# A change to a kernel

A Trainium2 kernel in raw Bass. Each change is traced through the code before it is run; then its result is given, and at the end why.

## The inputs

From the reference program:

~~~python
D_MODEL = 1024
BATCH = 1
SEQ = 256
DEPTH = 2
D_FF = 2816
CHUNK = 128
A_GROUPS = 8
A_GROUP_DIM = 128
A_WIDTH = A_GROUPS * A_GROUP_DIM
B_HEAD_DIM = 64
B_WIDTH = D_MODEL
B_HEADS = B_WIDTH // B_HEAD_DIM
DECAY_LORA = 64
AAA_LORA = 64
MV_LORA = 32
GATE_WIDTH = 2 * D_MODEL
SHIFT_WIDTH_FIRST = 3 * B_WIDTH + DECAY_LORA + AAA_LORA
SHIFT_WIDTH_REST = SHIFT_WIDTH_FIRST + MV_LORA
IN_WIDTH_FIRST = GATE_WIDTH + 2 * A_WIDTH + SHIFT_WIDTH_FIRST
IN_WIDTH_REST = GATE_WIDTH + 2 * A_WIDTH + SHIFT_WIDTH_REST
NORM_EPS = 1e-6
LN_EPS = 1e-5
GN_EPS = 64e-5
_first_inputs = first_inputs
_narrow_inputs = first_inputs
GRID_W = 64
CTX_LEN = 256
N_MIXERS = 3
HEAD_DIM = 64
ROPE_BASE = 10000.0
ROPE_PAIRS_PER_AXIS = HEAD_DIM // 4
Q_BLOCK = 128
NEG_INF = -1e30
DIFF_HEADS = D_MODEL // (2 * HEAD_DIM)
NA_HEADS = D_MODEL // HEAD_DIM
NA_KH_MAX = 8
NA_KW = 16
SWA_HEADS = D_MODEL // HEAD_DIM
SWA_KV_HEADS = SWA_HEADS // 4
SWA_WINDOW = 128
CONV_W = 3
def setup_inputs(seed=0):
    out = dict(first_inputs(seed))
    for name, value in second_inputs(seed + 1).items():
        if name != "x":
            out[name + "_2"] = value
    return out
def setup_inputs(seed=0):
    import zlib
    import numpy as np
    out = dict(_drawn_inputs(seed))
    spreads = {}
    factors = {'ada_b_2': 2.918,
     'norm_mix_2': 5.543,
     'ffn_conv_b_2': 7.887,
     'a_subln_2': 5.155,
     'b_rpb_2': 4.207}
    for name, (base, spread) in spreads.items():
        noise = np.random.default_rng([zlib.crc32(name.encode()), seed]).standard_normal(out[name].shape)
        drawn = base * np.exp(spread * noise) if base else spread * noise
        out[name] = __import__('jax').numpy.asarray(drawn.astype(out[name].dtype))
    for name, factor in factors.items():
        out[name] = (out[name] * factor).astype(out[name].dtype)
    return out
~~~

## The kernel

This version passes the check below. Parts that the changes do not touch are left out, as marked.

~~~python
from contextlib import ExitStack, contextmanager
import numpy as np
import concourse.bass as bass
from concourse import mybir
F32 = mybir.dt.float32
F32R = mybir.dt.float32r
ACT = mybir.ActivationFunctionType
ALU = mybir.AluOpType
AX = mybir.AxisListType
P = 128
D = 1024
T = 256
NT = T // P
KT = D // P
F = 2816
FT = F // P
LORA = 64
MV = 32
CHUNK = 64
HEADS = 16
HD = 64
# ... lines 22 to 26 left out
DECAY = float(np.exp(np.float32(-0.5)))
LAM_INIT = 0.2
SCALE = 0.125
C_ID, C_TRI, C_TRIX, C_TRIU, C_ONE = 0, 128, 256, 384, 512
C_GRAM = 640
C_LEVEL = C_GRAM + 256
# ... lines 33 to 39 stand in the diff
    row, col = a[:, None], a[None, :]
    same = row // CHUNK == col // CHUNK
    i, j = a[:, None] % CHUNK, np.arange(CHUNK)[None, :]
    out = np.zeros((P, NCONST), np.float32)
    out[:, C_ID:C_ID + P] = row == col
    out[:, C_TRI:C_TRI + P] = ((row <= col) & same) * np.float32(-DECAY)
# ... lines 46 to 48 left out
    out[:, C_GRAM:C_GRAM + 256] = np.concatenate([i < j, i <= j, i < j, i <= j], 1)
    for n in range(6):
        m = (i >> (n + 1) == j >> (n + 1)) & (i >> n & 1 == 1) & (j >> n & 1 == 0)
        if n:
            out[:, C_LEVEL + CHUNK * (n - 1):C_LEVEL + CHUNK * n] = m | (i == j)
# ... lines 54 to 60 stand in the diff
def rope_constants():
    t = np.arange(T)
    inv = (np.float32(10000.0) ** (-np.arange(16, dtype=np.float32) / np.float32(16))).astype(np.float32)
    ar = (t // 64).astype(np.float32)[:, None] * inv
    ac = (t % 64).astype(np.float32)[:, None] * inv
    cos = np.concatenate([np.cos(ar), np.cos(ar), np.cos(ac), np.cos(ac)], 1)
# ... lines 67 to 79 left out
NCOL = G_SUB + 1
def stream_plan():
    plan, at = {}, 0
# ... lines 83 to 117 left out
Q_PART, K_PART, V_PART = range(3)
# ... lines 119 to 125 left out
    for j, (s, part, half) in enumerate(order):
# ... lines 127 to 131 left out
        self.eng, self.sems = eng, sems
        self.base, self.local, self.i, self.per = {}, {}, None, {}
    def next(self, view, k=1):
        if self.i is None:
            self.base[view] = self.base.get(view, 0) + k
            return self.base[view]
        self.local[view] = self.local.get(view, 0) + k
        return self.i * self.per[view] + (self.base.get(view, 0) + self.local[view])
# ... lines 140 to 148 left out
def build(nc, wstream, wada, vecs, cols, consts, x_in, ctx_in, mus, lora, lort, wst, convw, cc, lam,
          toe, rope, out, mod_scr, vfirst_scr):
    ctx = ExitStack()
    with ctx:
# ... lines 153 to 168 left out
        X = sb("X", [P, NT, D])
        HA_hi, HA_lo = sb("HA_hi", [P, KT, T], F32R), sb("HA_lo", [P, KT, T], F32R)
        K_ = sb("K_", [P, NCONST])
        COL = sb("COL", [P, NCOL])
        SS = sb("SS", [P, 32])
        RS = sb("RS", [P, 32])
# ... lines 175 to 177 left out
        GAM = sb("GAM", [P, 32])
        MODC = sb("MODC", [P, 2, 4, KT, 2])
        MODS = sb("MODS", [P, 2, 2, KT, 2])
        CB = sb("CB", [P, KT, 32])
        GT = sb("GT", [P, 2, 2, 2, KT])
# ... lines 183 to 192 left out
        R, K, V = ar("R", 0, [P, NT, D]), ar("K", 8, [P, NT, D]), ar("V", 16, [P, NT, D])
        KK, AA = ar("KK", 24, [P, NT, D]), ar("AA", 32, [P, NT, D])
        T1 = ar("T1", 40, [P, NT, D])
        LOR = ar("LOR", 48, [P, NT, 160])
        LORT = ar("LORT", 50, [P, 3, T])
        WA = ar("WA", 56, [P, 2, D])
        MU = ar("MU", 72, [P, SHIFT[1]])
        PREV = ar("PREV", 85, [P, 2, NT, 512])
        DIF = ar("DIF", 40, [P, NT, 512])
        ADAS = ar("ADAS", 89, [P, 2, 512])
        EX = ar("EX", 56, [P, 2, D])
        BP = ar("BP", 72, [P, NT, D])
# ... lines 205 to 210 left out
        S_SUM, S = ar("S_SUM", 49, [P, 4, CHUNK]), ar("S", 50, [P, 2, 4, CHUNK])
# ... lines 212 to 217 left out
        QTX, QTC = ar("QTX", 8, [P, KT, T]), ar("QTC", 16, [P, KT, T])
# ... lines 219 to 236 left out
        ACC = [ctx.enter_context(nc.psum_tensor(f"ACC{i}", [P, NT, 512], F32)) for i in range(2)]
        TPP = ctx.enter_context(nc.psum_tensor("TP", [P, 2, 512], F32))
        TP = [TPP[:, i, :] for i in range(2)]
        MM = ctx.enter_context(nc.psum_tensor("MM", [P, 2, 512], F32))
        M = [MM[:, i, :] for i in range(2)]
        A4 = [ACC[0][:, 0, :], ACC[0][:, 1, :], ACC[1][:, 0, :], ACC[1][:, 1, :]]
        MIXED, MOD_BANK = A4[0], A4[1]
        SUM_BANK = (M[0], M[0], MOD_BANK)
        STATE = M[1][:, CHUNK * 4:CHUNK * 8]
        LEFT = (MIXED, M[1], M[1], M[1])
        INV = (ACC[1], TPP)
# ... lines 248 to 254 stand in the diff
                 "mu_land", "mu_rest", "lora_tanh", "lora_tr", "sig_ready", "vsig_ready", "asig_ready",
                 "gn_done", "r_done", "bonus_ready", "merge_done", "res_ready", "x_half", "sq_ready", "sq_free", "diag_ready", "norm_ready",
                 "rb_ready", "rs_pre", "cw_land", "rope_land", "exp_ready",
                 "exp_used", "param_land", "v_stored", "vf_land", "gam_ready", "turned_ready", "abt_ready",
# ... lines 259 to 266 left out
        sem = {n: ctx.enter_context(nc.semaphore(n)) for n in names}
        block = ctx.enter_context(nc.Block())
        column_table = cols
        def row(v):
            return vecs[v:v + 1, :].broadcast_to([P, D])
        def whole(t):
            return t[:, :, :].rearrange("p t n -> p (t n)")
        def heads(t):
            return t[:, :, :].rearrange("p t (h d) -> p (t h) d", d=HD)
        def shifted(l, n):
# ... lines 277 to 279 left out
            half = (n - 1) % 2
# ... lines 281 to 283 left out
        CHUNKS = (slice(0, CHUNK), slice(CHUNK, 2 * CHUNK))
        def side(ch, n):
            return CHUNKS[ch ^ n % 2]
        def place(n, at=0):
# ... lines 288 to 317 left out
        def _(eng):
            x_rows = x_in.rearrange("a (t p) d -> p (a t) d", p=P)
            for u, name in enumerate(("x_land", "x_rest")):
                half = slice(512 * u, 512 * u + 512)
                eng.dma_start(X[:, :, half], x_rows[:, :, half]).then_inc(sem[name], 16)
                eng.dma_start(raw[:, u, :], wstream[u]).then_inc(sem[f"land{u}"], 16)
            def narrow(l):
                for u in low_rank_units(l):
                    eng.wait_ge(sem["lo_ready"], u + 1 - RAW)
                    eng.dma_start(raw[:, u % RAW, 0:unit_width(u)], wstream[u][:, 0:unit_width(u)]) \
                        .then_inc(sem[f"land{u % RAW}"], 16)
            def stream(a, b):
                for u in range(a, a + a % RAW):
                    eng.wait_ge(sem["lo_ready"], u + 1 - RAW)
                    eng.dma_start(raw[:, u % RAW, :], wstream[u]).then_inc(sem[f"land{u % RAW}"], 16)
                with eng.Fori((a + 1) // RAW, b // RAW) as i:
                    for s in range(RAW):
                        eng.wait_ge(sem["lo_ready"], i * RAW + (s + 1 - RAW))
                        eng.dma_start(raw[:, s, :], wstream[bass.ds(i * RAW + s, 1), :, :]
                                      .rearrange("a p n -> p (a n)")).then_inc(sem[f"land{s}"], 16)
                for u in range(b // RAW * RAW, b):
                    eng.wait_ge(sem["lo_ready"], u + 1 - RAW)
                    eng.dma_start(raw[:, u % RAW, :], wstream[u]).then_inc(sem[f"land{u % RAW}"], 16)
            landed = [0] * ADA_SLOTS
            def modulation(l):
# ... lines 343 to 349 stand in the diff
                    if n < ADA_SLOTS:
                        eng.wait_ge(sem["unit_done"], PB_END[l] - SPLIT + n // 2 + 1)
                    else:
                        eng.wait_ge(sem["ada_used"], ADA_UNITS * l + n + 1 - ADA_SLOTS)
                    parts = ada_parts(n)
                    for k in range(parts):
                        if parts > 1:
                            before = (n if k else n - 1) % ADA_SLOTS
                            eng.wait_ge(sem[f"ada_land{before}"], landed[before])
# ... lines 359 to 372 left out
            for n in range(3, 16):
                eng.wait_ge(sem["bias_free"], n - 2)
# ... lines 375 to 382 left out
        def _(pe):
# ... lines 384 to 388 left out
            def mm(*a, **k):
                return pe.matmul(*a, skip_group_check=True, **k)
            def unit_wide(h_hi, h_lo, part, width=512, tiles=NT, mid=None, fresh=False):
                ready = c.next("lo_ready")
                pe.wait_ge(sem["hi_ready"], ready)
# ... lines 394 to 411 left out
                    pe.wait_ge(sem["lo_ready"], ready)
# ... lines 413 to 421 left out
                    pe.wait_ge(sem["lo_ready"], ready)
# ... lines 423 to 430 left out
                pe.wait_ge(sem["hi_ready"], ready)
# ... lines 432 to 449 left out
                pe.wait_ge(sem["lo_ready"], ready)
# ... lines 451 to 473 left out
                            pe.wait_ge(sem["lo_ready"], c.next("lo_ready"))
# ... lines 475 to 501 left out
                    pe.wait_ge(sem["lo_ready"], c.next("lo_ready"))
# ... lines 503 to 511 left out
                    pe.wait_ge(sem["lo_ready"], c.next("lo_ready"))
# ... lines 513 to 531 left out
            def turn(src, n, dst=None, k0=0):
                pe.wait_ge(sem[f"tp_free{st['tp'] % 2}"], c.next(f"tp_free{st['tp'] % 2}"))
                bank = TP[st["tp"] % 2]
# ... lines 535 to 589 left out
            def mixer(l):
# ... lines 591 to 597 left out
                pe.wait_ge(sem[f"tp_free{st['tp'] % 2}"], c.next(f"tp_free{st['tp'] % 2}"))
                bank = TP[st["tp"] % 2]
                for t in range(NT):
                    last = pe.transpose(bank[:, P * t:P * t + P], LOR[:, t, 0:P], ident())
                if l:
                    for t in range(NT):
                        last = pe.transpose(bank[0:MV, T + P * t:T + P * t + P], LOR[:, t, P:P + MV], ident())
                last.then_inc(sem["tp_ready"], 1)
                st["tp"] += 1
                for j in range(2):
# ... lines 608 to 648 stand in the diff
                for p in range(4):
                    turned_keys(0, p)
                for i in range(4):
# ... lines 652 to 658 left out
                if l:
                    pe.transpose(M[0][0:CHUNK, 0:P], GT[:, :, :, :, :].rearrange("p l w s k -> p (l w s k)"),
                                 ident()).then_inc(sem["gt_ready"], 1)
# ... lines 662 to 667 left out
                for t in range(NT):
                    pe.wait_ge(sem[f"acc_free{st['b'] % 2}"], c.next(f"acc_free{st['b'] % 2}"))
# ... lines 670 to 672 left out
                    last.then_inc(sem["acc_ready"], 1)
# ... lines 674 to 681 left out
            def mod_units(l, a, b):
                for n in range(a, b):
                    group, k = divmod(n, 8)
                    if k == 0 and group:
                        pe.wait_ge(sem["ada_copied"], 3 * l + group)
                    pe.wait_ge(sem[f"ada_land{n % ADA_SLOTS}"], c.next(f"ada_land{n % ADA_SLOTS}", 16 * ada_parts(n)))
                    for j in range(4):
                        last = mm(MOD_BANK[32 * j:32 * j + 32, :], CB[:, k, :],
                                  ADW[:, ada_slot(l, n), 512 * j:512 * j + 512], start=k == 0, stop=k == 7)
                    last.then_inc(sem["ada_used"], 1)
            def gate_products():
                bank = st["b"] % 2
                pe.wait_ge(sem[f"acc_free{bank}"], c.next(f"acc_free{bank}"))
                pe.wait_ge(sem["lo_ready"], c.next("lo_ready"))
# ... lines 696 to 702 left out
            def mod_sums(l, group):
                pe.wait_ge(sem["ada_copied"], 3 * l + group + 1)
                bank = SUM_BANK[group]
                for f in range(4):
                    at = 32 * group + 8 * f
                    last = mm(bank[:, at:at + 8], ADAS[:, group % 2, P * f:P * f + P],
                              K_[:, C_SEL:C_SEL + 8], start=True, stop=True)
                last.then_inc(sem["ada_sum"], 1)
            def turned_keys(i, p):
                g, t = divmod(i, 2)
                for n, src in enumerate((KK, R, AA, K)):
# ... lines 714 to 719 stand in the diff
                    for b in range(2):
                        at = 256 * (p % 2) + P * b
                        for tok in CHUNKS:
                            for hb, of in enumerate(CHUNKS):
                                last = mm(KEYS[2 * pair + hb][tok, at:at + P].rearrange("p (a n) -> p a n", a=2),
# ... lines 725 to 756 left out
            def final_inverse():
                for n in range(8):
                    for ch in range(2):
                        across = CHUNKS[1 - ch]
                        last = mm(FINAL[n % 2][side(ch, n), place(n)], TM[across, n, :], XX[across, n, 1, :],
                                  start=True, stop=True)
                    if n >= 6:
# ... lines 764 to 770 stand in the diff
                    last = mm(MIXED[side(ch, n), place(n)], LGX[i % 2][CHUNKS[ch], n, CHUNK:2 * CHUNK],
                              V[CHUNKS[ch], t, head(g, n)], start=n < 2, stop=first)
                if first:
                    last.then_inc(sem["pp_ready"], 1)
            def chain_keys(i, ch):
                g, t = divmod(i, 2)
                q, rows = 2 * t + ch, CHUNKS[ch]
# ... lines 778 to 794 left out
            def chain_solve(l, i, ch):
                q, rows = 2 * (i % 2) + ch, CHUNKS[ch]
# ... lines 797 to 799 left out
                for n in range(8):
                    half = side(ch, n)
# ... lines 802 to 804 left out
            def chain_state(i, ch):
                g, t = divmod(i, 2)
                rows = CHUNKS[ch]
# ... lines 808 to 815 left out
            def chain_output(i, ch):
                g, t = divmod(i, 2)
                q, rows = 2 * t + ch, CHUNKS[ch]
# ... lines 819 to 821 left out
                for n in range(8):
                    last = mm(M[0][side(ch, n), place(n)], LGX[i % 2][rows, n, 0:CHUNK], U[rows, 1 - n % 2, n // 2, :],
                              start=False, stop=True)
                last.then_inc(sem["y_ready"], 1)
                st["y"] += 1
            def wkv_call(l, i):
# ... lines 828 to 833 stand in the diff
                units("pairs")
# ... lines 835 to 840 stand in the diff
                    if h == 0:
                        units("halves")
# ... lines 843 to 863 left out
                if i == 0:
                    pe.wait_ge(sem["exp_ready"], 6 * l + 6)
                    mod_sums(l, 0)
                    pe.wait_ge(sem["keys_ready"], c.next("keys_ready"))
# ... lines 868 to 895 left out
            def project(l):
                turned = turned_after(l)
                for j, (s, _, _) in enumerate(projections(l)):
                    block_wide(*((HB_hi, HB_lo) if s else (HA_hi, HA_lo)), fresh=j in (0, 6),
                               between=first_scores if j + 1 == len(turned) else None)
# ... lines 901 to 914 left out
            def scores(n, s, q, hp):
                keys = slice(T, 2 * T) if s else slice(0, 2 * T)
                for hb in range(2):
                    rows = slice(HD * hb, HD * hb + HD)
# ... lines 919 to 942 left out
            def values_across(n, hp):
                pe.wait_ge(sem["o_free"], c.next("o_free"))
                pe.wait_ge(sem["at_ready"], c.next("at_ready", 2))
                for k in range(4):
                    for hb in range(2):
                        rows = slice(HD * hb, HD * hb + HD)
# ... lines 949 to 1032 left out
        class Side:
# ... lines 1034 to 1047 left out
            def pair(self):
                self.b += 1
                return ACC[(self.b - 1) % 2]
            def bank(self):
                self.tp += 1
                return TP[(self.tp - 1) % 2]
            def acc_free(self):
                return sem[f"acc_free{(self.b - 1) % 2}"]
            def tp_free(self):
# ... lines 1057 to 1068 left out
        def _(act):
# ... lines 1070 to 1081 left out
                    act.activation(w_hi[:, s, 0:w], unit[:, 0:w], ACT.Copy).then_inc(sem["hi_ready"], 1)
# ... lines 1083 to 1090 left out
                    .then_inc(sem[("hi_half", "hi_ready")[half]], 1)
# ... lines 1092 to 1096 left out
                last.then_inc(sem["ss_ready"], 1)
# ... lines 1098 to 1106 left out
                last.then_inc(sem["ss_ready"], 1)
# ... lines 1108 to 1112 left out
                    quarter_squares(1, t).then_inc(sem["ss_ready"], 1)
# ... lines 1114 to 1134 left out
                last.then_inc(sem["ss_ready"], 1)
# ... lines 1136 to 1143 left out
                last.then_inc(sem["ss_ready"], 1)
# ... lines 1145 to 1154 left out
            def feature_hi(dst, gain=None):
                act.wait_ge(sem["tp_ready"], c.next("tp_ready"))
                bank = e.bank()[:, :].rearrange("p (k n) -> p k n", n=T)
# ... lines 1158 to 1194 left out
            def evacuate(dst, name, func=ACT.Identity, width=512, ahead=2):
                act.wait_ge(sem["unit_done"], e.reached())
                acc = e.pair()
                for t in range(NT):
                    last = act.activation(dst[:, t, :], acc[:, t, 0:width], func, scale=RN[:, t:t + 1])
                last.then_inc(sem[name], 1)
                act.drain().then_inc(e.acc_free(), 1)
                split(ahead)
            def cols(t, j):
                return t[:, :, 512 * j:512 * j + 512]
            def mod_copy(l, group):
                act.wait_ge(sem["ada_used"], ADA_UNITS * l + 8 * group + 8)
                act.activation(ADAS[:, group % 2, :], MOD_BANK[:, :], ACT.Copy).then_inc(sem["ada_copied"], 1)
# ... lines 1208 to 1216 left out
            def inverse(h):
                act.wait_ge(sem["u_ready"], c.next("u_ready"))
                act.activation(XX[:, 4 * h:4 * h + 4, :, :].rearrange("p n a x -> p a n x"),
                               INV[h][:, :, 0:256].rearrange("p a (n x) -> p a n x", n=4),
                               ACT.Copy).then_inc(sem["x_ready"], 1)
            def final_inverse():
                for h in range(2):
                    act.wait_ge(sem["u_ready"], c.next("u_ready"))
                    act.activation(XF[:, h, :, :], four(FINAL[h][:, 0:256]), ACT.Copy).then_inc(sem["x_ready"], 1)
            def keys_out():
                act.wait_ge(sem["pp_ready"], c.next("pp_ready"))
                act.activation(PM[:, :, :], four(MIXED[:, 0:256]), ACT.Copy).then_inc(sem["pm_ready"], 1)
            def solved(ch):
                rows = CHUNKS[ch]
# ... lines 1231 to 1233 left out
            def even_output(i, ch):
                g, t = divmod(i, 2)
                rows = CHUNKS[ch]
                act.wait_ge(sem["y_ready"], c.next("y_ready"))
                act.activation(four(R[:, t, 512 * g:512 * g + 512])[rows, 0:8:2, :], four(M[0][rows, 0:256]), ACT.Copy) \
                    .then_inc(sem["y_done"], 1)
            def wkv_call(l, i, between):
# ... lines 1241 to 1247 stand in the diff
                    ch = (j - 1) // 2
                    if i and j % 2:
                        keys_out()
                    for h in range(2):
                        inverse(h)
                    if i and j % 2:
                        solved(ch)
# ... lines 1255 to 1260 stand in the diff
                    turned(i + 1, 1)
                final_inverse()
                if i < 3:
                    turned(i + 1, 2)
                    turned(i + 1, 3)
            def wkv_end(l):
                keys_out()
                solved(0)
                act.wait_ge(sem["ada_used"], ADA_UNITS * l + 18)
# ... lines 1270 to 1278 left out
            def mixer(l):
# ... lines 1280 to 1284 left out
                if l == 0:
                    act.wait_ge(sem["lam_ready"], c.next("lam_ready"))
                    act.activation(ST[:, 20:22], ST[:, 18:20], ACT.Exp).then_inc(sem["lam_exp"], 1)
# ... lines 1288 to 1290 left out
                    act.activation(CB[:, :, :].rearrange("p k (s n) -> p k s n", s=2),
                                   CC[:, :].rearrange("p (k s) -> p k s", s=2).unsqueeze(3).broadcast_to([P, KT, 2, 16]),
                                   ACT.Copy).then_inc(sem["cc_ready"], 1)
                evacuate(cols(R, 1), "p_ready")
                act.wait_ge(sem["mix_done"], c.next("mix_done", 2))
# ... lines 1296 to 1301 left out
                bank = e.bank()
                for part in range(2):
                    rows = slice(LORA * part, LORA * part + LORA)
                    last = act.activation(LORT[rows, part, :], bank[rows, 0:T], ACT.Copy)
                if l:
                    last = act.activation(LORT[0:MV, 2, :], bank[0:MV, T:2 * T], ACT.Copy)
# ... lines 1308 to 1327 stand in the diff
                root(32)
                n = 0
                def factors(sums, *signs):
                    nonlocal n
                    for sign in signs:
                        if n >= 2:
                            act.wait_ge(sem["exp_used"], c.next("exp_used"))
                        act.activation(EX[:, n % 2, :], sums[:, :, :].rearrange("p t n -> p (t n)"), ACT.Exp,
                                       scale=sign).then_inc(sem["exp_ready"], 1)
                        n += 1
                def before():
                    act.wait_ge(sem["acc_ready"], c.next("acc_ready"))
                    factors(ACC[1], 1.0)
# ... lines 1341 to 1353 stand in the diff
                    wkv_call(l, i, lambda: factors(MM, signs.pop(0)))
                wkv_end(l)
                phase()
                split(2)
                evacuate(cols(GATE_A, 0), "gate_ready", ACT.Sigmoid)
# ... lines 1359 to 1419 left out
            def take_turned(s, part, groups):
                for g in groups:
                    act.wait_ge(sem["tp_ready"], c.next("tp_ready"))
                    bank = e.bank()
                    dst = (QTC if s else QTX)[:, 2 * g:2 * g + 2, :] if part == Q_PART else \
# ... lines 1425 to 1431 left out
            def turned_probs(n, nk, at):
                act.wait_ge(sem["tp_ready"], c.next("tp_ready"))
                bank = e.bank()
# ... lines 1435 to 1503 left out
            def conv_ffn(l, s):
# ... lines 1505 to 1511 left out
                def conv(b, dyn=None):
# ... lines 1513 to 1518 left out
                    for h in range(2):
                        bank = acc[:, h, :]
# ... lines 1521 to 1572 left out
        def _(dve):
# ... lines 1574 to 1581 left out
                    dve.wait_ge(sem["hi_ready"], c.next("hi_ready"))
                    w = UNIT if c.i is not None else unit_width(e.u)
                    dve.tensor_tensor(w_lo[:, s, 0:w], unit[:, 0:w], w_hi[:, s, 0:w].bitcast(F32),
                                      ALU.subtract).then_inc(sem["lo_ready"], 1)
# ... lines 1586 to 1593 left out
                    last.then_inc(sem["lo_ready"], 1)
                e.u += half
            tt, ts, stt = dve.tensor_tensor, dve.tensor_scalar, dve.scalar_tensor_tensor
# ... lines 1597 to 1602 left out
            def cols(t, j):
                return t[:, :, 512 * j:512 * j + 512]
            def both(v):
                return v.unsqueeze(1).broadcast_to([P, NT, D])
            def per_head(v, n, d):
                return v.unsqueeze(2).broadcast_to([P, n, d])
# ... lines 1609 to 1616 left out
            def feature_lo(dst, dst_hi, gain=None):
                c.next("tp_ready")
                dve.wait_ge(sem["hi_feat"], c.next("hi_feat"))
                bank = e.bank()[:, :].rearrange("p (k n) -> p k n", n=T)
# ... lines 1621 to 1629 left out
            def features_scaled(hi, lo, scaled, rest, groups=range(KT // 2)):
# ... lines 1631 to 1633 left out
                for g in groups:
                    dve.wait_ge(sem["tp_ready"], c.next("tp_ready"))
                    bank = e.bank()
# ... lines 1637 to 1667 left out
                dve.wait_ge(sem["ss_ready"], c.next("ss_ready"))
# ... lines 1669 to 1705 left out
            def ffn_residual(n):
# ... lines 1707 to 1712 left out
                stt(x, acc[:, :, :], 0.5, x, ALU.mult, ALU.add).then_inc(e.acc_free(), 1)
                dve.drain().then_inc(sem["x_half"], 1)
            def mixer_residual(n):
# ... lines 1716 to 1719 left out
                acc = e.pair()
                tt(x, acc[:, :, :], x, ALU.add).then_inc(e.acc_free(), 1)
                dve.drain().then_inc(sem["x_half"], 1)
                if n == 0:
                    split(1)
# ... lines 1725 to 1751 stand in the diff
                    if step < 2:
                        tt(first, first, (v, rate)[step], (ALU.subtract, ALU.mult)[step])
                    else:
                        tt(v, v, first, ALU.add)
                    dve.drain()
            def bonus(l, g, t, step):
                of, part = slice(512 * g, 512 * g + 512), EX[:, 0, 0:512]
                if step == 0:
                    if (g, t) == (0, 0):
                        dve.wait_ge(sem["rk_land"], c.next("rk_land", 16))
# ... lines 1762 to 1767 left out
            def scaled_keys(t):
                dve.wait_ge(sem["exp_ready"], c.next("exp_ready"))
                stt(KK[:, t, :], KK[:, t, :], -1.0, EX[:, t, :], ALU.mult, ALU.mult).then_inc(sem["exp_used"], 1)
            def scaled_rest(t, steps=range(3)):
                for step in steps:
                    if step < 2:
                        dve.wait_ge(sem["exp_ready"], c.next("exp_ready"))
                    v = (R, AA, K)[step]
                    last = tt(v[:, t, :], v[:, t, :], EX[:, t if step else 1 - t, :], ALU.mult)
                    if t == 0 and step != 1:
                        last.then_inc(sem["exp_used"], 1)
# ... lines 1779 to 1785 stand in the diff
                        tt(dif, prev, p_, ALU.subtract)
                        dve.drain()
                    elif step == 1:
                        tt(dif, dif, MU[:, mu:mu + w].unsqueeze(1).broadcast_to([P, NT, w]), ALU.mult)
                        dve.drain()
# ... lines 1791 to 1804 stand in the diff
                dve.wait_ge(sem["ada_sum"], 3 * l + group + 1)
                sums = SUM_BANK[group][:, 32 * group:32 * group + 32] \
                    .rearrange("p (f j s) -> p f j s", f=4, j=4)
                for m in (2 * group, 2 * group + 1):
                    at = G_ADA + 48 * l + 8 * m
                    bias = COL[:, at:at + 8].rearrange("p (a f) -> p f a", f=4).unsqueeze(3).broadcast_to([P, 4, 2, 2])
                    if m in (2, 5):
                        dst = GT[:, l, m // 3, :, :].rearrange("p s (a f) -> p f a s", f=4)
                    else:
                        dst = MODC[:, l, (0, 1, None, 2, 3)[m], :, :].rearrange("p (a f) s -> p f a s", f=4)
# ... lines 1815 to 1831 left out
            def other_grams(i, h):
                for hb in range(2):
                    tt(LGX[i % 2][:, 4 * h + hb:4 * h + 4:2, :],
                       KEYS[2 * h + hb].rearrange("p (a n) -> p a n", a=2)[:, :, CHUNK:4 * CHUNK],
                       mask(C_GRAM + CHUNK, 2, 3 * CHUNK), ALU.mult).then_inc(sem["lg_ready"], 1)
            def level(j, h):
                dve.wait_ge(sem["t_ready"], c.next("t_ready"))
                tt(TM[:, 4 * h:4 * h + 4, :], four(INV[h][:, 0, 0:256]),
                   mask(C_LEVEL + CHUNK * (j - 1), 4, CHUNK), ALU.mult).then_inc(sem["tm_ready"], 1)
            def new_state(i, ch):
# ... lines 1842 to 1848 left out
                got = four(STATE)
                if q:
                    tt(S_SUM[:, :, :], got, S[:, q % 2, :, :], ALU.add)
                    dve.drain()
                    got = S_SUM[:, :, :]
                tt(S[:, (q + 1) % 2, :, :], got, gam, ALU.mult).then_inc(sem["s_done"], 1)
            def odd_output(i, ch):
                g, t = divmod(i, 2)
                dve.wait_ge(sem["y_ready"], c.next("y_ready"))
                dve.tensor_copy(four(R[:, t, 512 * g:512 * g + 512])[CHUNKS[ch], 1:8:2, :],
# ... lines 1859 to 1870 stand in the diff
                    if l == 0:
                        dve.drain().then_inc(sem["v_ready"], 1)
# ... lines 1873 to 1878 left out
                if l and i == 1 and j in (2, 3, 4):
                    v_residual(slice(1, 2), 0, (j - 2,))
                    if j == 4:
                        dve.drain().then_inc(sem["v_ready"], 1)
                if l and (i, j) == (1, 5):
                    v_residual(slice(0, 2), 1, (0,))
                if l and (i, j) == (2, 1):
                    v_residual(slice(0, 2), 1, (1, 2))
                    dve.drain().then_inc(sem["v_ready"], 1)
# ... lines 1888 to 1922 left out
            def group_norm():
# ... lines 1924 to 1940 left out
                dve.drain().then_inc(sem["bc_free"], 1)
# ... lines 1942 to 1944 left out
                dve.drain().then_inc(sem["bc_free"], 1)
# ... lines 1946 to 1949 left out
            def mixer(l):
# ... lines 1951 to 1953 left out
                for n in range(7):
# ... lines 1955 to 1959 left out
                    if n == 2:
                        dve.wait_ge(sem["mu_rest"], c.next("mu_rest", 16))
# ... lines 1962 to 1975 stand in the diff
                phase()
                split(2)
                group_norm()
                if l:
                    dve.wait_ge(sem["gt_ready"], c.next("gt_ready"))
                    dve.tensor_copy(GTT[:, :], M[0][0:CHUNK, 0:P]).then_inc(sem["gt_copied"], 1)
# ... lines 1982 to 1995 left out
                dve.wait_ge(sem["ss_ready"], c.next("ss_ready"))
# ... lines 1997 to 2002 left out
                dve.drain().then_inc(sem["bc_free"], 1)
                v = vector()
                tt(VA[:, :, :], VA[:, :, :], both(v), ALU.add)
                dve.drain().then_inc(sem["bc_free"], 1)
# ... lines 2007 to 2011 left out
                    dve.wait_ge(sem["acc_ready"], c.next("acc_ready"))
# ... lines 2013 to 2042 left out
                dve.wait_ge(sem["ss_ready"], c.next("ss_ready"))
# ... lines 2044 to 2051 left out
                    dve.wait_ge(sem["ss_ready"], c.next("ss_ready"))
# ... lines 2053 to 2073 left out
                dve.wait_ge(sem["ss_ready"], c.next("ss_ready"))
                ts(RS[:, 2:4], SS[:, 0:2], 1.0 / D, NORM_EPS, ALU.mult, ALU.add)
            def half_rates():
                dve.wait_ge(sem["ss_ready"], c.next("ss_ready", 2))
# ... lines 2078 to 2083 left out
                dve.wait_ge(sem["ss_ready"], c.next("ss_ready"))
# ... lines 2085 to 2233 left out
                    dve.drain().then_inc(sem["bc_free"], 1)
# ... lines 2235 to 2266 left out
                dve.drain().then_inc(sem["bc_free"], 1)
# ... lines 2268 to 2296 left out
            def conv_ffn(l, s, src):
# ... lines 2298 to 2303 left out
                def conv(b, dyn=None):
                    e.skip(2, 1)
                    acc = US[:, 0, :, :] if dyn is None else ACC[(e.b - 1) % 2]
                    for h in range(2):
                        dve.wait_ge(sem["cv_ready"], c.next("cv_ready"))
                        bank = acc[:, h, :]
# ... lines 2310 to 2365 left out
                dve.drain().then_inc(sem["bc_free"], 1)
# ... lines 2367 to 2381 left out
            dve.drain().then_inc(sem["bc_free"], 1)
# ... lines 2383 to 2392 left out
        def _(pool):
# ... lines 2394 to 2402 left out
                    pool.wait_ge(sem["bc_free"], c.next("bc_free"))
# ... lines 2404 to 2407 left out
            def shifts(l):
                for n in range(7):
                    src, w, _ = shifted(l, n)
                    dst = PREV[:, n % 2, :, 0:w]
# ... lines 2412 to 2418 left out
                    pool.wait_ge(sem["p_ready"], c.next("p_ready"))
                    if n >= 2:
                        pool.wait_ge(sem["mix_done"], 7 * l + n - 1)
# ... lines 2422 to 2426 left out
                pool.wait_ge(sem["ss_ready"], 5 * l + 2)
# ... lines 2428 to 2433 left out
                    pool.wait_ge(sem["lo_ready"], PB_END[l])
                    pool.dma_start(VF[:, :, :], vfirst_scr).then_inc(sem["vf_land"], 16)
                pool.wait_ge(sem["keys_ready"], c.next("keys_ready", 2))
                pool.dma_start(EX[:, 1, :], row(10 * l + V_RK)).then_inc(sem["rk_land"], 16)
                pool.wait_ge(sem["mix_done"], c.next("mix_done", 7))
# ... lines 2439 to 2451 left out
                    pool.wait_ge(sem["gt_copied"], c.next("gt_copied"))
# ... lines 2453 to 2495 left out
def _stream(i):
# ... lines 2497 to 2510 left out
    qkv, up, down = i["a_wqkv_2"][0], _units(_paired(i["ffn_up_2"][0])), _units_down(i["ffn_down_2"][0])
# ... lines 2512 to 2522 left out
def kernel(**inputs):
# ... lines 2524 to 2527 left out
    cols = np.zeros((P, NCOL), np.float32)
# ... lines 2529 to 2532 left out
        for at, name in ((G_FFN1, "ffn1_norm"), (G_MIX, "mix_norm"), (G_FFN2, "ffn2_norm"), (G_NMIX, "norm_mix_2"),
                         (G_NFFN, "norm_ffn_2")):
# ... lines 2535 to 2571 left out
    got = run_bass_kernel_spmd(nc, [arrays], core_ids=[0])
    return got.results[0]["out"]
~~~

## The check

Each version is built for the chip and then run in the instruction-level simulator with its race detector on. The run must end, and the outputs must be finite and agree with the reference within bounds. A version can fail by a data race, a semaphore race, a deadlock, NaN or inf, wrong values, a read of memory that it has not written, or a refusal by the build. The simulator fills memory that was never written with NaN and refuses most reads of bytes that still belong to an earlier tile.

## Change 1, to the kernel above

~~~diff
--- before.py
+++ after.py
@@ -33,7 +33,7 @@
 C_PAIR_T = C_LEVEL + 5 * CHUNK
 C_ID64 = C_PAIR_T + CHUNK
 C_CHUNK = C_ID64 + CHUNK
-C_SEL = C_CHUNK + 2
+C_SEL = C_CHUNK + 32
 NCONST = C_SEL + 8
 def constants():
     a = np.arange(P)
@@ -54,7 +54,7 @@
     out[:, C_PAIR_T:C_PAIR_T + CHUNK] = ((j >> 1 == i >> 1) & (j & 1 == 1) & (i & 1 == 0)) | (i == j)
     out[:, C_ID64:C_ID64 + CHUNK] = i == j
     for c in range(2):
-        out[:, C_CHUNK + c] = (a // CHUNK == c) * np.float32(-DECAY)
+        out[:, C_CHUNK + 16 * c:C_CHUNK + 16 * c + 16] = (row // CHUNK == c) * np.float32(-DECAY)
     for n in range(8):
         out[:, C_SEL + n] = a == 16 * n
     return out
@@ -248,7 +248,7 @@
         KEYS = (A4[2], TP[0], A4[3], TP[1])
         FINAL = (A4[3], TP[1])
         names = ["land0", "land1", "ada_land0", "ada_land1", "ada_land2", "ada_land3",
-                 "ada_land4", "ada_land5", "ada_land6", "ada_land7", "ada_used", "ada_copied", "ada_sum", "gt_ready", "gt_copied", "bc0", "bc1", "kk_ready", "keys_ready", "kk_summed", "v_ready", "rk_land", "hi_ready", "hi_half", "lo_ready",
+                 "ada_land4", "ada_land5", "ada_land6", "ada_land7", "ada_used", "ada_copied", "ada_sum", "gt_ready", "gt_copied", "bc0", "bc1", "kk_ready", "keys_ready", "gam_copied", "v_ready", "rk_land", "hi_ready", "hi_half", "lo_ready",
                  "unit_done", "acc_ready", "acc_free0", "acc_free1", "tp_ready", "tp_free0", "tp_free1",
                  "tf_ready", "hi_feat", "feat_ready", "xn_ready", "ss_ready", "rs_ready", "sil_ready",
                  "hid_ready", "bc_free", "phase_done", "p_ready", "mix_done", "shift0", "shift1", "zero_ready",
@@ -343,7 +343,7 @@
                 for n in range(ADA_UNITS):
                     if l and n == GATE_AHEAD:
                         eng.wait_ge(sem["ada_used"], ADA_UNITS * l + n + 1 - ADA_SLOTS)
-                        eng.wait_ge(sem["v_ready"], 3)
+                        eng.wait_ge(sem["v_ready"], 4)
                         for u in range(PB_END[l], PB_END[l] + RAW):
                             eng.wait_ge(sem["lo_ready"], u + 1 - RAW)
                             eng.dma_start(raw[:, u % RAW, :], wstream[u]).then_inc(sem[f"land{u % RAW}"], 16)
@@ -608,41 +608,48 @@
                     block_wide(HA_hi, HA_lo)
                 pe.wait_ge(sem["lora_tr"], c.next("lora_tr"))
                 pe.wait_ge(sem["param_land"], c.next("param_land", 32))
-                def up(w, part):
+                def up(w, part, banks=ACC):
                     for t in range(NT):
-                        pe.wait_ge(sem[f"acc_free{st['b'] % 2}"], c.next(f"acc_free{st['b'] % 2}"))
+                        if banks is ACC:
+                            bank = ACC[st["b"] % 2]
+                            pe.wait_ge(sem[f"acc_free{st['b'] % 2}"], c.next(f"acc_free{st['b'] % 2}"))
+                            st["b"] += 1
+                        else:
+                            bank = banks[t]
                         for n in range(2):
-                            last = mm(ACC[st["b"] % 2][:, n, :], LORT[:, part, P * t:P * t + P],
+                            last = mm(bank[:, n, :], LORT[:, part, P * t:P * t + P],
                                       w[:, 512 * n:512 * n + 512], start=True, stop=True)
                         last.then_inc(sem["acc_ready"], 1)
-                        st["b"] += 1
                 def sums(t, tri):
                     if tri == C_TRIX:
                         pe.wait_ge(sem["acc_free1"], c.next("acc_free1"))
                     for n in range(2):
-                        last = mm((ACC[1] if tri == C_TRIX else MM)[:, n, :], K_[:, tri:tri + P],
+                        last = mm((ACC[1] if tri == C_TRIX else (TPP, MM)[t])[:, n, :], K_[:, tri:tri + P],
                                   T1[:, t, 512 * n:512 * n + 512], start=True, stop=True)
                     last.then_inc(sem["acc_ready"], 1)
                 up(WA[:, 1, :], 1)
-                up(WA[:, 0, :], 0)
+                for b in range(2):
+                    pe.wait_ge(sem[f"tp_free{b}"], c.next(f"tp_free{b}", 0) + 1)
+                up(WA[:, 0, :], 0, (MM, TPP))
                 if l:
                     up(WA[:, 1, :], 2)
                 if l == 0:
                     pe.wait_ge(sem["cc_ready"], c.next("cc_ready"))
                 st["b"] += 1 - st["b"] % 2
+                pe.wait_ge(sem["acc_free0"], c.next("acc_free0", 0) + 1)
+                mod_units(l, 0, 2)
                 pe.wait_ge(sem["sig_ready"], c.next("sig_ready"))
                 sums(0, C_TRIX)
+                pe.wait_ge(sem["sig_ready"], c.next("sig_ready"))
                 sums(0, C_TRI)
-                pe.wait_ge(sem["acc_free0"], c.next("acc_free0", 0) + 1)
-                mod_units(l, 0, 3)
-                pe.wait_ge(sem["sig_ready"], c.next("sig_ready"))
-                for t in range(NT):
-                    for q in range(KT):
-                        last = mm(MIXED[:, 4 * q + 2 * t:4 * q + 2 * t + 2], T1[:, t, P * q:P * q + P],
-                                  K_[:, C_CHUNK:C_CHUNK + 2], start=True, stop=True)
+                for half in range(2):
+                    for t in range(NT):
+                        at = 32 * (2 * half + t)
+                        last = mm(MIXED[at:at + 32, :], K_[:, C_CHUNK:C_CHUNK + 32], T1[:, t, 512 * half:512 * half + 512],
+                                  start=True, stop=True)
                 last.then_inc(sem["gam_ready"], 1)
+                mod_units(l, 2, 3)
                 sums(1, C_TRIX)
-                pe.wait_ge(sem["exp_ready"], 6 * l + 3)
                 sums(1, C_TRI)
                 pe.wait_ge(sem["keys_ready"], c.next("keys_ready"))
                 pe.wait_ge(sem["acc_free1"], c.next("acc_free1", 0) + 1)
@@ -714,6 +721,13 @@
                     last = pe.transpose(KEYS[p][:, P * n:P * n + P],
                                         src[:, t, P * (4 * g + p):P * (4 * g + p) + P], ident())
                 last.then_inc(sem["turned_ready"], 1)
+            def chunk_sums(l):
+                pe.wait_ge(sem["gam_copied"], 2 * l + 1)
+                got = MIXED[:, 0:32].rearrange("p (h f x) -> p h f x", h=2, f=4)
+                for f in range(4):
+                    last = mm(got[:, :, f, :], ADAS[:, 0, P * f:P * f + P],
+                              K_[:, C_SEL:C_SEL + 8].rearrange("p (h x) -> p h x", h=2), start=True, stop=True)
+                last.then_inc(sem["gam_ready"], 1)
             def grams(i, pair):
                 pe.wait_ge(sem["abt_ready"], c.next("abt_ready", 2))
                 for p in (2 * pair, 2 * pair + 1):
@@ -764,7 +778,7 @@
                         last.then_inc(sem["u_ready"], 1)
             def values_keys(l, i, ch):
                 g, t = divmod(i, 2)
-                if ch == 0 and i in ((2,), (1, 2))[l]:
+                if ch == 0 and i in ((2,), (0, 1, 2))[l]:
                     pe.wait_ge(sem["v_ready"], c.next("v_ready"))
                 first = t == 0 and ch == 0
                 for n in range(8):
@@ -828,6 +842,8 @@
                 def units(where):
                     mod_units(l, *MOD_AT[i].get(where, (0, 0)))
                 grams(i, 0)
+                if i == 0:
+                    chunk_sums(l)
                 if i == 3:
                     pe.wait_ge(sem["y_done"], 2 * st["y"])
                     mod_sums(l, 1)
@@ -835,6 +851,8 @@
                 grams(i, 1)
                 if i:
                     values_keys(l, i - 1, 0)
+                else:
+                    pe.wait_ge(sem["gam_copied"], 2 * l + 2)
                 for h in range(2):
                     first_inverse(i, h)
                     level_left(l, i, 1, h)
@@ -1241,7 +1259,7 @@
                 if i == 3:
                     mod_copy(l, 1)
                 for h in range(2):
-                    if i == 0:
+                    if i == 0 and h == 0:
                         between()
                     left_inverse(i, h)
                 for j in range(1, 5):
@@ -1255,6 +1273,8 @@
                     elif i:
                         even_output(i - 1, ch)
                     elif j == 2:
+                        between()
+                    elif j == 3:
                         mod_copy(l, 0)
                 if i < 3:
                     turned(i + 1, 0)
@@ -1308,20 +1328,19 @@
                 last.then_inc(sem["lora_tr"], 1)
                 act.drain().then_inc(e.tp_free(), 1)
                 evacuate(cols(V, 0), "p_ready", ahead=0)
+                evacuate(cols(V, 1), "p_ready", ahead=0)
                 act.wait_ge(sem["kk_ready"], c.next("kk_ready"))
-                act.activation(whole(AA), whole(KK), ACT.Square).then_inc(sem["ss_ready"], 1)
-                evacuate(cols(V, 1), "p_ready", ahead=0)
-                def sigmoid(dst, name):
+                act.activation(whole(BP), whole(KK), ACT.Square).then_inc(sem["ss_ready"], 1)
+                def sigmoid(dst, name, banks=ACC):
                     for t in range(NT):
                         act.wait_ge(sem["acc_ready"], c.next("acc_ready"))
-                        acc = e.pair()
-                        act.activation(dst[:, t, :], acc[:, :, :].rearrange("p t n -> p (t n)"), ACT.Sigmoid) \
+                        bank = e.pair() if banks is ACC else banks[t]
+                        act.activation(dst[:, t, :], bank[:, :, :].rearrange("p t n -> p (t n)"), ACT.Sigmoid) \
                             .then_inc(sem[name], 1)
-                        act.drain().then_inc(e.acc_free(), 1)
-                act.wait_ge(sem["kk_summed"], c.next("kk_summed"))
+                        if banks is ACC:
+                            act.drain().then_inc(e.acc_free(), 1)
                 sigmoid(AA, "asig_ready")
-                act.wait_ge(sem["mix_done"], 7 * l + 6)
-                sigmoid(T1, "sig_ready")
+                sigmoid(T1, "sig_ready", (MM, TPP))
                 if l:
                     act.wait_ge(sem["lo_ready"], PB_END[l])
                     sigmoid(VSIG, "vsig_ready")
@@ -1341,13 +1360,16 @@
                     act.drain().then_inc(sem["acc_free1"], 1)
                 e.b += 1 - e.b % 2
                 before()
+                act.wait_ge(sem["gam_ready"], c.next("gam_ready"))
+                act.wait_ge(sem["mix_done"], 7 * l + 6)
+                act.activation(ADAS[:, 0, :], MIXED[:, :], ACT.Copy).then_inc(sem["gam_copied"], 1)
                 act.wait_ge(sem["acc_ready"], c.next("acc_ready"))
-                factors(MM, 1.0, -1.0)
-                act.wait_ge(sem["gam_ready"], c.next("gam_ready"))
-                act.activation(GAM[:, :], MIXED[:, 0:32], ACT.Exp)
+                factors(TPP, 1.0, -1.0)
                 before()
                 for p in range(4):
                     turned(0, p)
+                act.wait_ge(sem["gam_ready"], c.next("gam_ready"))
+                act.activation(GAM[:, :], MIXED[:, 0:32], ACT.Exp).then_inc(sem["gam_copied"], 1)
                 act.wait_ge(sem["acc_ready"], c.next("acc_ready"))
                 signs = [1.0, -1.0]
                 for i in range(4):
@@ -1725,27 +1747,30 @@
             def to_feat(v):
                 return v.rearrange("p t n -> p (t n)")
             def prepare(l):
-                for _ in range(4 + 2 * l):
-                    c.next("acc_ready")
-                    e.b += 1
+                c.next("acc_ready", 4 + 2 * l)
+                e.b += 2 + 2 * l
                 e.b += 1 - e.b % 2
                 ka = vector()
                 dve.wait_ge(sem["asig_ready"], c.next("asig_ready", 2))
-                stt(BP[:, :, :], AA[:, :, :], -1.0, both(ka), ALU.add, ALU.mult)
-                dve.drain().then_inc(sem["bc_free"], 1)
-                stt(whole(K), whole(BP), 1.0, whole(K), ALU.add, ALU.mult)
+                mixed_keys(0, ka)
                 dve.wait_ge(sem["rs_ready"], c.next("rs_ready"))
-                tt(heads(KK), heads(KK), per_head(RS[:, :], 32, HD), ALU.mult)
+                unit_rows(0)
+                tt(AA[:, 0, :], AA[:, 0, :], KK[:, 0, :], ALU.mult)
                 dve.drain()
-                tt(whole(AA), whole(AA), whole(KK), ALU.mult)
-                dve.drain()
-                if l:
-                    dve.wait_ge(sem["vf_land"], c.next("vf_land", 16))
-                    dve.wait_ge(sem["vsig_ready"], c.next("vsig_ready", 2))
-                    v_residual(slice(0, 1), 0)
                 scaled_keys(0)
                 scaled_rest(0)
                 dve.drain().then_inc(sem["keys_ready"], 1)
+                mixed_keys(1, ka)
+                dve.drain().then_inc(sem["bc_free"], 1)
+                unit_rows(1)
+            def mixed_keys(t, ka):
+                stt(BP[:, t, :], AA[:, t, :], -1.0, ka, ALU.add, ALU.mult)
+                dve.drain()
+                stt(K[:, t, :], BP[:, t, :], 1.0, K[:, t, :], ALU.add, ALU.mult)
+            def unit_rows(t):
+                rows = KK[:, t, :].rearrange("p (h d) -> p h d", d=HD)
+                tt(rows, rows, per_head(RS[:, HEADS * t:HEADS * t + HEADS], HEADS, HD), ALU.mult)
+                dve.drain()
             def v_residual(t, g, steps=range(3)):
                 v, first, rate = (cols(z, g)[:, t, :] for z in (V, VF, VSIG))
                 for step in steps:
@@ -1779,7 +1804,7 @@
             def shift_mix(l, n, steps=range(3)):
                 p_, w, mu = shifted(l, n)
                 prev = PREV[:, n % 2, :, 0:w]
-                dif = EX[:, 0, :].rearrange("p (t n) -> p t n", t=NT) if n == 6 else DIF[:, :, 0:w]
+                dif = DIF[:, :, 0:w] if n < 5 else prev if n == 5 else EX[:, 0, :].rearrange("p (t n) -> p t n", t=NT)
                 for step in steps:
                     if step == 0:
                         dve.wait_ge(sem[f"shift{n % 2}"], c.next(f"shift{n % 2}", 48))
@@ -1791,14 +1816,16 @@
                     else:
                         tt(p_, p_, dif, ALU.add)
                         dve.drain().then_inc(sem["mix_done"], 1)
-            def unit_keys():
+            def unit_keys(l):
                 v = vector()
                 tt(KK[:, :, :], K[:, :, :], both(v), ALU.mult).then_inc(sem["kk_ready"], 1)
                 dve.drain().then_inc(sem["bc_free"], 1)
+                shift_mix(l, 5, (0, 1))
                 dve.wait_ge(sem["ss_ready"], c.next("ss_ready"))
-                dve.tensor_reduce(SS[:, :], heads(AA), AX.X, ALU.add)
-                dve.drain().then_inc(sem["kk_summed"], 1)
+                dve.tensor_reduce(SS[:, :], heads(BP), AX.X, ALU.add)
+                dve.drain()
                 rates(32, floor=1e-24)
+                shift_mix(l, 5, (2,))
             def mask(col, n, width=P):
                 return K_[:, col:col + width].unsqueeze(1).broadcast_to([P, n, width])
             def mod_columns(l, group):
@@ -1859,12 +1886,22 @@
                                 four(M[0][CHUNKS[1 - ch], 0:256])).then_inc(sem["y_done"], 1)
             def beside(l, i, j):
                 if i == 0:
-                    if 1 <= j <= 3:
-                        scaled_rest(1, (j - 1,))
-                    if j == 3:
+                    if j == 1:
+                        tt(AA[:, 1, :], AA[:, 1, :], KK[:, 1, :], ALU.mult)
+                        dve.drain()
+                    if j == 2:
+                        scaled_keys(1)
+                    if 2 <= j <= 4:
+                        scaled_rest(1, (j - 2,))
+                    if j == 4:
                         dve.drain().then_inc(sem["keys_ready"], 1)
-                    if j >= 4:
-                        shift_mix(l, 6, (j - 4,))
+                    if j == 5:
+                        shift_mix(l, 6, (0, 1))
+                    if l and j == 5:
+                        dve.wait_ge(sem["vf_land"], c.next("vf_land", 16))
+                        dve.wait_ge(sem["vsig_ready"], c.next("vsig_ready", 2))
+                        v_residual(slice(0, 1), 0)
+                        dve.drain().then_inc(sem["v_ready"], 1)
                 if (i, j) == (1, 1):
                     mod_columns(l, 0)
                     shift_mix(l, 6, (2,))
@@ -1962,14 +1999,13 @@
                     if l == 0 and n == 2:
                         lam_factor()
                     if n == 5:
-                        unit_keys()
-                    if n < 6:
+                        unit_keys(l)
+                    if n < 5:
                         shift_mix(l, n)
                 e.skip_turns(1)
                 prepare(l)
                 e.b += 4
                 c.next("acc_ready", 4)
-                scaled_keys(1)
                 for i in range(4):
                     wkv_call(l, i)
                 wkv_end(l)
~~~

### Trace

1. Hunks in order.
 - Constants: `C_SEL = C_CHUNK + 32`; the chunk selector becomes two blocks of 16 columns.
 - Names: `kk_summed` goes, `gam_copied` comes.
 - DMA gate: `v_ready` 3 becomes 4.
 - PE mixer: the decay `up` moves to MM/TPP; `sums(0, C_TRI)` goes to TPP; the chunk sums become four row strips of MIXED; `mod_units` splits 0–2 and 2–3; the `exp_ready` 6l+3 wait goes.
 - PE call: new `chunk_sums`, a wait on `gam_copied` 2l+2, and a `v_ready` wait at i=0.
 - ACT: the second `between()` moves to j==2, `mod_copy(l, 0)` to j==3; Square goes to BP after V's second evacuation; MIXED is copied to `ADAS[:, 0]`; the GAM exponent comes later.
 - DVE: `prepare` is split by token tile; shift 5 runs in PREV, inside `unit_keys`; `beside` is rescheduled.

2. Chunk-sum arithmetic. `row // CHUNK == c` has shape [128,1] and fills 16 columns. The strip at `at = 32 * (2 * half + t)` starts at 0, 32, 64, 96, and row at+16c holds chunk c of tile t. All 128 rows are written before the copy. `C_SEL` column n picks row 16n, so n = 4·half+2t+c. In `got`, the column is 16h+4f+x with h=half and x=2t+c. The old column was 4q+2t+c with q=4·half+f, which is the same number. Output and moving views are both [P,2,4]; M=32 outputs at 32-aligned starts match what `mod_units` already issues. Each product has start and stop set, so the clearing of bits, which the Trainium skill's PSUM page says covers the bank in the written quadrants, loses no partial sum. Layout agrees.

3. Does MIXED get overwritten early? The ACT copy waits `gam_ready`, then increments `gam_copied` to 2l+1. `chunk_sums` waits for 2l+1, writes columns 0–31 and increments `gam_ready`. The GAM exponent waits for that and makes `gam_copied` 2l+2; PE waits for 2l+2 before `first_inverse(0, ...)`. Two increments and two waits per layer on each side. ACT reaches the second wait after four `turned(0, p)`, fed by `turned_keys` issued before `grams`. No cycle. `mod_units(l, 2, 3)` writes A4[1], another bank.

4. ADAS and PREV share bytes: PREV spans 85 to 93 in KiB units and ADAS 89 to 93, so ADAS lies on PREV slot 1. Shift 5 now uses slot 1 in place. Could ACT overwrite it? `act.wait_ge(sem["mix_done"], 7 * l + 6)` precedes the copy, and the sixth increment follows shift 5's last add and drain. Shift 6 uses slot 0 (85–89). The later `mod_copy(l, 0)` comes after the second `gam_ready` wait, hence after PE has read ADAS.

5. Square into BP at 72. BP occupies 72–80, which is MU columns 0–2047, while shifts 5 and 6 still read MU. The offsets `mu` stand in lines left out. The old code also wrote BP in `prepare` before shift 6, so V's second half was already outside those columns. With R and K each 1024 wide ahead of V, V's first half starts at 2048 or above. Shifts 0–4 are drained before `kk_ready`. That access closes as far as printed lines reach. Removing `kk_summed` is consistent: the reduction now reads BP, so the AA sigmoid overwrites nothing it needs; DVE itself rewrites BP later, after a drain.

6. T1 starts at 40, as does DIF. The removed wait before the T1 sigmoid protected shift 5's DIF. Shift 5 no longer uses DIF; shift 4's final drain precedes `kk_ready`, on which ACT waits before the sigmoids. Closed.

7. PSUM banks. `up` part 0 writes MM (t=0) and TPP (t=1). The TPP writer waits on both `tp_free` at base+1, without consuming, so the last turn is freed. `sums(0, C_TRIX)` follows `sig_ready` one; `sums(0, C_TRI)` into TPP follows `sig_ready` two, raised after ACT read TPP. `sums(1, C_TRI)` into MM follows `sig_ready` one. The lost 6l+3 wait kept MM from being overwritten under its exponents; those now read TPP. TPP is next written by `turned_keys(0, p)`, after `keys_ready`, which DVE raises after waiting for `exp_ready` three. `mod_units(l, 0, 2)` writes ACC[0] after the `acc_free0` wait.

8. Counts. `acc_ready` per layer, before `wkv_call`: 2+2+2l, then four sums; ACT consumes AA 2, T1 2, VSIG 2l, then four, in PE's order. The `b` counter moves by 2+2l on PE, ACT and DVE.

9. EX slots by hand: n=0 slot 0, n=1 slot 1, n=2 slot 0 after `exp_used` 1, n=3 slot 1 after 2, n=4 slot 0 after 3, n=5 slot 1 after 4. Tile 0 increments three times, `scaled_keys(1)` the fourth. `scaled_rest(1)` reads slot 0 at n=4's value, then slot 1 at n=5's. Is there a cycle? At j==2 ACT waits for `exp_used` 4, which DVE gives in `beside` j==2; ACT has by then issued both inverses of j==2. DVE's `beside` j==3 waits for exponent six, which ACT issues at j==2. No cycle.

10. DVE data. `AA[:, 1]` is multiplied by KK at j==1, drained, before `scaled_keys(1)` scales KK at j==2. `unit_rows(1)` ends with a drain. K of tile 0 is drained by `unit_rows(0)` before `scaled_rest(0)`. GAM's write now precedes exponent five on ACT; DVE waits for exponent five before any `new_state`. At j==5, shift 6 uses `EX[:, 0]`, whose last reader was step 0 at j==2; the Pool's load goes to slot 1.

11. `v_ready`: layer 0 raises it to 1; layer 1 at (0,5), (1,4), (2,1) to 4. PE waits 1, then 2, 3, 4, each before tiles 0, 1 and group 1 are read. The DMA gate's 4 is the same event as the old 3.

12. Could ACT's second V evacuation before Square deadlock with DVE, which waits for `ss_ready`? It needs PE's V block and its `lo_ready`. ACT has no splits left there (`ahead=0`); DVE's split calls sit in left-out lines, so only this cannot be fully closed. Likewise PE's `mod_sums(l, 0)` needs the j==3 copy; its block follows the level code, which is partly left out.

13. Weighing: every printed overlap has a line that orders it and the counts balance. The riskiest new access is the copy into ADAS over PREV, closed by the `mix_done` 7l+6 wait; next is Square over MU. The residual risk is an unseen split position. The forecast is a pass.

Verdict before the run: it passes the check (chance of passing: 80 in 100).

### Result

The version passed the check. It also gave the right result on a Trainium2 chip.

## Why change 1 passed

A near version read memory that it had not written, or went out of bounds:

~~~text
RuntimeError: Attempt to read data for sbuf tensor PREV_87 (id: 44) accessed memory that's potentially conflicting with
  - LGX1_97 (line 162, 
~~~

From that version to this one:

~~~diff
--- before.py
+++ after.py
@@ -1805,5 +1805,5 @@
                 p_, w, mu = shifted(l, n)
                 prev = PREV[:, n % 2, :, 0:w]
-                dif = prev if n >= 5 else DIF[:, :, 0:w]
+                dif = DIF[:, :, 0:w] if n < 5 else prev if n == 5 else EX[:, 0, :].rearrange("p (t n) -> p t n", t=NT)
                 for step in steps:
                     if step == 0:
~~~

The easiest place to break is shift 6, whose steps span two calls. `beside` runs `shift_mix(l, 6, (0, 1))` at (0, 5), but `shift_mix(l, 6, (2,))` only at (1, 1). The difference must therefore survive into call 1.

Slot 6 % 2 = 0 of PREV cannot hold it that long. Call 1 uses `LGX[i % 2]`, which is LGX1; `other_grams` is one printed writer. The near version's message says that a read of PREV met memory potentially conflicting with LGX1. The differing line there was `dif = prev if n >= 5`, which kept shift 6's difference in PREV. The failing read is likely step 2's `tt(p_, p_, dif, ALU.add)`; the message does not name the instruction, and LGX1's placement is in left-out lines.

Here `EX[:, 0, :]` holds the difference for n == 6, as in the passing kernel. PREV is last read at (0, 5). The last earlier printed reader of that EX slot is `scaled_rest(1, (0,))` at j == 2, and Pool's load goes to `EX[:, 1, :]`. Only n == 5 works in PREV, and its three steps all finish inside `unit_keys`.

The deciding rule comes from the message and the code: the simulator refuses most reads, under the old name, of bytes that an overlapping tensor has taken over.

The trace in hindsight. The forecast was right. Step 10 decided most: it places shift 6 in `EX[:, 0]` and finds its last reader at j == 2, which agrees with `scaled_rest` for tile 1. Steps 4 and 6 close shift 5 in PREV, against ADAS and T1. The gap is that no step follows shift 6's difference from (0, 5) to (1, 1), nor mentions LGX1, the overlap that the near run exposed. Step 5 rested on unseen `mu` offsets and a guessed column order, and step 12 on unseen split positions. The pass settles both doubts for the simulated run; the chip run gave the right result as well.

To carry over. When a change moves a temporary into another buffer's bytes, check separately, for each index it serves, how long the value must live. An index whose steps are spread over later calls can outlive the buffer even where its neighbour does not.
